# A change to a kernel

A Trainium2 kernel in Tile. Each change is traced through the code before it is run; then its result is given, and at the end why.

## The inputs

From the reference program:

~~~python
D_MODEL = 1024
BATCH = 1
SEQ = 1024
DEPTH = 1
PLE_DIM = 256
N_DIFF_HEADS = 8
DIFF_HEAD_DIM = 64
DIFF_V_DIM = 2 * DIFF_HEAD_DIM
N_RET_HEADS = 4
RET_KEY_DIM = 128
RET_VAL_DIM = 2 * RET_KEY_DIM
D_FF = 4 * D_MODEL
Q_BLOCK = 128
RET_CHUNK = 128
EPS = 1e-6
DIFF_QK_W = N_DIFF_HEADS * 2 * DIFF_HEAD_DIM
DIFF_V_W = N_DIFF_HEADS * DIFF_V_DIM
RET_QK_W = N_RET_HEADS * RET_KEY_DIM
RET_V_W = N_RET_HEADS * RET_VAL_DIM
IN_SPLITS = (DIFF_QK_W, DIFF_QK_W, DIFF_V_W,
             RET_QK_W, RET_QK_W, RET_V_W, RET_V_W,
             D_MODEL, D_MODEL)
D_IN = sum(IN_SPLITS)
kernel_name = "hybrid_diffattn_retention_gated_block"
_drawn_inputs = setup_inputs
def setup_inputs(seed: int = 0) -> dict:
    key = jax.random.key(seed)
    ks = jax.random.split(key, 24)
    f32 = jnp.float32
    nrm = lambda k, shape, s: (jax.random.normal(k, shape, f32) * s)
    gain = lambda k, shape: 1.0 + 0.02 * jax.random.normal(k, shape, f32)
    L = DEPTH
    return {
        "x": nrm(ks[0], (BATCH, SEQ, D_MODEL), 1.0),
        "p": nrm(ks[1], (DEPTH, BATCH, SEQ, PLE_DIM), 1.0),
        "g_mix": gain(ks[2], (L, D_MODEL)),
        "w_in": nrm(ks[3], (L, D_MODEL, D_IN), D_MODEL ** -0.5),
        "lam_q1": nrm(ks[4], (L, DIFF_HEAD_DIM), 0.1),
        "lam_k1": nrm(ks[5], (L, DIFF_HEAD_DIM), 0.1),
        "lam_q2": nrm(ks[6], (L, DIFF_HEAD_DIM), 0.1),
        "lam_k2": nrm(ks[7], (L, DIFF_HEAD_DIM), 0.1),
        "g_diff_sub": gain(ks[8], (L, DIFF_V_DIM)),
        "g_ret_sub": gain(ks[9], (L, N_RET_HEADS, RET_VAL_DIM)),
        "w_branch_diff": nrm(ks[10], (L, DIFF_V_W, D_MODEL), DIFF_V_W ** -0.5),
        "w_branch_ret": nrm(ks[11], (L, RET_V_W, D_MODEL), RET_V_W ** -0.5),
        "w_out": nrm(ks[12], (L, D_MODEL, D_MODEL), D_MODEL ** -0.5),
        "g_mlp": gain(ks[13], (L, D_MODEL)),
        "w_ff1": nrm(ks[14], (L, D_MODEL, D_FF), D_MODEL ** -0.5),
        "w_ff2": nrm(ks[15], (L, D_FF, D_MODEL), D_FF ** -0.5),
        "g_ple": gain(ks[16], (L, D_MODEL)),
        "w_ple_gate": nrm(ks[17], (L, D_MODEL, D_MODEL), D_MODEL ** -0.5),
        "w_ple": nrm(ks[18], (L, PLE_DIM, D_MODEL), PLE_DIM ** -0.5),
        "g_final": gain(ks[19], (D_MODEL,)),
    }
def setup_inputs(seed=0):
    import zlib
    import numpy as np
    out = dict(_drawn_inputs(seed))
    spreads = {}
    factors = {'g_mix': 2.93,
     'lam_k1': 4.391,
     'lam_q2': 4.605,
     'g_diff_sub': 178.721,
     'g_ret_sub': 75.953,
     'g_mlp': 10.022,
     'g_ple': 200.0,
     'g_final': 22.994,
     'p': 8.0,
     'w_ple_gate': 8.0,
     'w_ple': 8.0}
    for name, (base, spread) in spreads.items():
        noise = np.random.default_rng([zlib.crc32(name.encode()), seed]).standard_normal(out[name].shape)
        drawn = base * np.exp(spread * noise) if base else spread * noise
        out[name] = __import__('jax').numpy.asarray(drawn.astype(out[name].dtype))
    for name, factor in factors.items():
        out[name] = (out[name] * factor).astype(out[name].dtype)
    return out
~~~

## The kernel

This version passes the check below. Parts that the changes do not touch are left out, as marked.

~~~python
import math
from contextlib import ExitStack
import numpy as np
import concourse.bass as bass
import concourse.tile as tile
from concourse import mybir
from concourse._compat import with_exitstack
F32 = mybir.dt.float32
F32R = mybir.dt.float32r
AF = mybir.ActivationFunctionType
ALU = mybir.AluOpType
AX = mybir.AxisListType
PSUM = bass.MemoryType.PSUM
DRAM = bass.MemoryType.DRAM
P = 128
S = 1024
D = 1024
KT = D // P
ST = S // P
HALF = 512
HA = 8
HR = 4
DV = 256
DFF = 4096
DPLE = 256
EPS = 1e-6
LAM_INIT = 0.8 - 0.6 * math.exp(0.0)
C_QA, C_KA, C_VA, C_QR, C_KR, C_VR, C_GR, C_GA, C_GG = (
    0, 1024, 2048, 3072, 3584, 4096, 5120, 6144, 7168)
GAMMA = [1.0 - 2.0 ** (-5.0 - h) for h in range(HR)]
MASKED = -1e30
PLAN = ((2, 2, 2, 2, 2, 2, 2, 2),) * HA
LAST = 4
RET_FILL = (1, 4)
BANKS = {"mm": 2, "qk": 3, "sm": 2, "po": 1}
def shape_constants():
    ident = np.eye(P, dtype=np.float32)
# ... lines 38 to 52 left out
def block_kernel(ctx: ExitStack, tc: tile.TileContext, t):
    nc = tc.nc
    count = [0]
    def uid(s):
        count[0] += 1
        return f"{s}_{count[0]}"
    big = ctx.enter_context(tc.tile_pool(name="big", bufs=1))
    small = ctx.enter_context(tc.tile_pool(name="small", bufs=1))
    pp = ctx.enter_context(tc.tile_pool(name="pp", bufs=2, space=PSUM))
    dram = ctx.enter_context(tc.tile_pool(name="dram", bufs=1, space=DRAM))
    def slot(tag, dt=F32, shape=(P, 2048), bufs=1):
        return big.tile(list(shape), dt, name=uid(tag), tag=tag, bufs=bufs)
    def bank(tag="mm"):
        return pp.tile([P, HALF], F32, name=uid(tag), tag=tag, bufs=BANKS[tag])
    def spill(name, *shape):
        return dram.tile([P, *shape], F32, name=name)
    def move(out, in_):
        nc.sync.dma_start(out=out.bitcast(F32), in_=in_.bitcast(F32))
    a21_d = spill("a21_d", 2, 4, HALF)
    qk_d = spill("qk_d", HA, 2, 2, S)
    va_d = spill("va_d", 2, ST, D)
    vr_d = spill("vr_d", 2, ST, D)
    qr_d = spill("qr_d", HR, 2, S)
    sg_d = spill("sg_d", KT, S)
    pe_d = spill("pe_d", ST, D)
    yr_d = spill("yr_d", 2, KT, S)
    mr_d = spill("mr_d", KT, S)
    ya_d = spill("ya_d", KT, S)
    gt_d = spill("gt_d", 16, S)
    x1_d = spill("x1_d", ST, D)
    u_d = spill("u_d", 7, DFF // 256, HALF)
    ident = small.tile([P, P], F32, name="ident")
    eps = small.tile([P, 1], F32, name="eps")
    mhalf = small.tile([P, 8], F32, name="mhalf")
    ones = small.tile([P, P], F32R, name="ones")
    gple = small.tile([P, KT], F32, name="gple")
    gret = small.tile([P, KT], F32, name="gret")
    gdif = small.tile([P, 1], F32, name="gdif")
    lam2 = small.tile([P, 4], F32, name="lam2")
    neglam = small.tile([P, 1], F32, name="neglam")
    def stat(n=1):
        return small.tile([P, 8], F32, name=uid("stat"), tag="stat", bufs=16)[:, 0:n]
    def split(src, hi, lo, scale=None):
        if scale is None:
            nc.scalar.copy(out=hi, in_=src)
            nc.vector.tensor_tensor(out=lo, in0=src, in1=hi.bitcast(F32), op=ALU.subtract)
        else:
            nc.scalar.activation(out=hi, in_=src, func=AF.Copy, scale=scale)
            nc.vector.scalar_tensor_tensor(
                out=lo, in0=src, scalar=scale, in1=hi.bitcast(F32), op0=ALU.mult, op1=ALU.subtract)
    def load_w(sources, tags=None):
        hi = slot(tags[0], F32R) if tags else slot("wh", F32R, bufs=2)
        lo = slot(tags[1], F32R) if tags else slot("wl", F32R, bufs=2)
        for i, src in enumerate(sources):
            raw = raw_tile()
            nc.sync.dma_start(out=raw.rearrange("p (a n) -> p a n", n=src.shape[-1]), in_=src)
            c = slice(i * 1024, (i + 1) * 1024)
            split(raw, hi[:, c], lo[:, c])
        return hi, lo
    def raw_tile():
        return slot("raw", F32, (P, 1024), bufs=3)
    def w_block(w, c0, n, k0, k1):
        return w[k0 * P:k1 * P, c0:c0 + n].rearrange("(kt p) n -> p kt n", p=P)
    def load_cols(w, c0):
        f = lambda a: a.rearrange("p (kt n) -> p kt n", n=256)
        hi, lo = load_w([w_block(w, c0, 256, 0, 4), w_block(w, c0, 256, 4, 8)])
        return f(hi), f(lo)
    def load_quad(w, quad, n0, tags=None):
        f = lambda a: a.rearrange("p (k n) -> p k n", k=4)
        hi, lo = load_w([w_block(w, n0, HALF, quad * 4 + k, quad * 4 + k + 2) for k in (0, 2)], tags)
        return f(hi), f(lo)
    def load_pair(w, r0, tags=None):
        f = lambda a: a.rearrange("p (k n) -> p k n", k=2)
        hi, lo = load_w([w_block(w, 0, D, r0 // P + k, r0 // P + k + 1) for k in (0, 1)], tags)
        return f(hi), f(lo)
    def act_tiles(tags, n=2):
        out = []
        it = iter(tags)
        for half in range(n):
            row = []
            for quad in range(2):
                hi = slot(next(it), F32R).rearrange("p (k s) -> p k s", k=4)
                lo = slot(next(it), F32R).rearrange("p (k s) -> p k s", k=4)
                row.append((hi, lo))
            out.append(row)
        return out
    def act_at(act, half, kt):
        hi, lo = act[half][kt // 4]
        return hi[:, kt % 4, :], lo[:, kt % 4, :]
    def t_steps(act, half, wh, wl, evac):
        ps = bank()
        for kt in range(KT):
            ah, al = act_at(act, half, kt)
            nc.tensor.matmul(out=ps, lhsT=wh(kt), rhs=ah, start=(kt == 0), stop=False)
            nc.tensor.matmul(out=ps, lhsT=wh(kt), rhs=al, start=False, stop=False)
            nc.tensor.matmul(out=ps, lhsT=wl(kt), rhs=ah, start=False, stop=(kt == KT - 1))
            if kt == KT - 1:
                evac(ps)
            if kt % 2:
                yield
    def n_steps(act, st, wh, wl, ps):
        half, o = st // 4, (st % 4) * P
        for kt in range(KT):
            ah, al = act_at(act, half, kt)
            ah, al = ah[:, o:o + P], al[:, o:o + P]
            nc.tensor.matmul(out=ps, lhsT=ah, rhs=wh(kt), start=(kt == 0), stop=False)
            nc.tensor.matmul(out=ps, lhsT=ah, rhs=wl(kt), start=False, stop=False)
            nc.tensor.matmul(out=ps, lhsT=al, rhs=wh(kt), start=False, stop=(kt == KT - 1))
            if kt % 4 == 3:
                yield
    def run(steps):
        for _ in steps:
            pass
    queue = []
    def fill(n):
        while n > 0 and queue:
            try:
                next(queue[0])
                n -= 1
            except StopIteration:
                queue.pop(0)
    def drain():
        fill(1 << 30)
    def rstd_of(ss, n):
        w = ss.shape[1]
        ms = stat(w)
        nc.vector.tensor_scalar(out=ms, in0=ss, scalar1=1.0 / n, scalar2=EPS, op0=ALU.mult, op1=ALU.add)
        r = stat(w)
        nc.gpsimd.tensor_tensor(out=r, in0=ms, in1=mhalf[:, 0:w], op=ALU.pow)
        return r
    def norm_rows(x, xn):
        ss = stat()
        nc.scalar.activation(out=xn, in_=x, func=AF.Square, accum_out=ss)
        r = rstd_of(ss, D)
        nc.vector.tensor_scalar(out=xn, in0=x, scalar1=r, scalar2=None, op0=ALU.mult)
    def norm_turn(xn, gcol, act, half, kts):
        for kt in kts:
            ps = bank("sm")
            for j in range(4):
                nc.tensor.transpose(out=ps[:, j * P:(j + 1) * P],
                                    in_=xn(half * 4 + j)[:, kt * P:(kt + 1) * P], identity=ident)
            hi, lo = act_at(act, half, kt)
            split(ps, hi, lo, scale=gcol[:, kt:kt + 1])
    def halves(tags):
        tiles = [slot(s).rearrange("p (a d) -> p a d", a=2) for s in tags]
        return lambda st: tiles[st // 2][:, st % 2, :]
    def hs(half):
        return slice(half * HALF, (half + 1) * HALF)
    def op_tiles(*tags):
        return [slot(s, F32R).rearrange("p (k s) -> p k s", k=4) for s in tags]
    def unit_prep(w, ca, cb, raw_tag, tt_tag, tags):
        raw = slot(raw_tag)
        for n, c0 in enumerate((ca, cb)):
# ... lines 206 to 209 left out
        def pair(tag, src):
            g = slot(tag, F32R, bufs=2 if tag[0] == "w" else 1).rearrange("p (c m) -> p c m", c=2)
            split(src, g[:, 0, :], g[:, 1, :])
            g = g.rearrange("p c (o k n) -> p c o k n", o=2, n=P)
            return [(g[:, 0, o], g[:, 1, o]) for o in range(2)]
        def sub(out, x, y):
            nc.vector.tensor_tensor(out=out, in0=x, in1=y, op=ALU.subtract)
# ... lines 217 to 232 left out
    def product(ps, w, a, first):
        for k in range(4):
            for n, (x, y) in enumerate(((w[0], a[0]), (w[0], a[1]), (w[1], a[0]))):
                nc.tensor.matmul(out=ps, lhsT=x[:, k, :], rhs=y[:, k, :], start=(first and k == 0 and n == 0),
                                 stop=(k == 3 and n == 2), skip_group_check=True)
    def product_n(ps, a, i, w, first):
        cs = slice(i * P, (i + 1) * P)
        for k in range(4):
            for n, (x, y) in enumerate(((a[0], w[0]), (a[0], w[1]), (a[1], w[0]))):
                nc.tensor.matmul(out=ps, lhsT=x[:, k, cs], rhs=y[:, k, :], start=(first and k == 0 and n == 0),
                                 stop=(k == 3 and n == 2), skip_group_check=True)
    def add(out, x, y, op=ALU.add, eng=None):
        (eng or nc.vector).tensor_tensor(out=out, in0=x, in1=y, op=op)
# ... lines 246 to 264 left out
    w_in = t["w_in"][0]
    T_TAGS = [f"T{i}" for i in range(8)]
# ... lines 267 to 270 left out
    xrow = {}
    def load_x0(st):
        xrow[st] = raw_tile()
        nc.sync.dma_start(out=xrow[st], in_=x_d[st * P:(st + 1) * P, :])
    def wide(tag):
        return slot(tag).rearrange("p (k n) -> p k n", k=4)
    def load_b(tag, c0, k0):
        b = wide(tag)
        for k in (0, 2):
            nc.sync.dma_start(out=b[:, k:k + 2, :], in_=w_block(w_in, c0, HALF, k0 + k, k0 + k + 2))
        return b
    def split_b(b):
        hi, lo = [slot(s, F32R, bufs=2).rearrange("p (k n) -> p k n", k=4) for s in ("wh", "wl")]
        for k in (0, 2):
            split(b[k // 2] if isinstance(b, list) else b[:, k:k + 2, :], hi[:, k:k + 2, :], lo[:, k:k + 2, :])
        return hi, lo
    load_x0(0)
    nc.sync.dma_start(out=gbc, in_=t["g_mix"].broadcast_to([P, D]))
    b11 = load_b("S0", C_VA, 0)
    load_x0(1)
    pn = slot("T6").rearrange("p (c e) -> p c e", e=DPLE)
    nc.sync.dma_start(out=pn, in_=t["p"][0, 0].rearrange("(c p) e -> p c e", p=P))
    b21 = load_b("S1", C_VA, 4)
    wp = slot("T7")
    nc.sync.dma_start(out=wp.rearrange("p (k n) -> p k n", k=2), in_=w_block(t["w_ple"][0], 0, D, 0, 2))
    load_x0(2)
    a11, a12 = op_tiles("T0", "T1"), op_tiles("T2", "T3")
    f11, f12 = wide("T4"), wide("T5")
    junk = slot("S3").rearrange("p (a d) -> p a d", a=2)
    def norm_row(st):
        x = xrow[st]
        ss = stat()
        nc.scalar.activation(out=junk[:, st % 2, :], in_=x, func=AF.Square, accum_out=ss)
        r = rstd_of(ss, D)
        nc.vector.scalar_tensor_tensor(out=x, in0=x, scalar=r, in1=gbc, op0=ALU.mult, op1=ALU.mult)
    def row_turned(st):
        x = xrow.pop(st)
        pt = []
        for quad in range(2):
            ps = bank("sm").rearrange("p (k s) -> p k s", s=P)
            for k in range(4):
                kt = quad * 4 + k
                nc.tensor.transpose(out=ps[:, k, :], in_=x[:, kt * P:(kt + 1) * P], identity=ident)
            pt.append(ps)
        if st + 3 < ST:
            load_x0(st + 3)
        return pt
    def first_half(st):
        cs = slice(st * P, (st + 1) * P)
        norm_row(st)
        for ps, f, (hi, lo) in zip(row_turned(st), (f11, f12), (a11, a12)):
            split(ps, hi[:, :, cs], lo[:, :, cs])
            nc.scalar.copy(out=f[:, :, cs], in_=ps)
    def second_half(st):
        cs = slice((st - 4) * P, (st - 3) * P)
        pt = row_turned(st)
        def small512(tag, bufs=1, dt=F32):
            return slot(tag, dt, (P, HALF), bufs=bufs).rearrange("p (k s) -> p k s", s=P)
        def put(f, op):
            split(f, op[0][:, :, cs], op[1][:, :, cs])
        f21, f1 = small512("o"), small512("sq")
        nc.scalar.copy(out=f21, in_=pt[0])
        add(f1, pt[1], f21)
        put(f1, s1)
        put(pt[1], a22)
        add(f1, f1, f11[:, :, cs], ALU.subtract)
        put(f1, s2o)
        add(f11[:, :, cs], f11[:, :, cs], f21, ALU.subtract, nc.gpsimd)
        add(f12[:, :, cs], f12[:, :, cs], f1, ALU.subtract, nc.gpsimd)
        hi, lo = small512("Ga", 2, F32R), small512("Ga", 2, F32R)
        split(f21, hi, lo)
        for i, d in enumerate((hi, lo)):
            move(a21_d[:, i, :, cs], d)
    def pe_steps():
        wph, wpl = [slot(s, F32R).rearrange("p (k n) -> p k n", k=2) for s in ("S10", "S11")]
        pT = [slot(s, F32R).rearrange("p (k s) -> p k s", k=2) for s in ("S6", "S9")]
        w = wp.rearrange("p (k n) -> p k n", k=2)
        for k in range(2):
            split(w[:, k, :], wph[:, k, :], wpl[:, k, :])
        for half in range(2):
            for k in range(2):
                pt = bank("sm")
                for j in range(4):
                    nc.tensor.transpose(out=pt[:, j * P:(j + 1) * P],
                                        in_=pn[:, half * 4 + j, k * P:(k + 1) * P], identity=ident)
                split(pt, pT[0][:, k, hs(half)], pT[1][:, k, hs(half)])
        yield
        for st in range(ST):
            ss_ = slice(st * P, (st + 1) * P)
            for n0 in (0, HALF):
                pe = bank("qk")
                mm = [(a[:, k, ss_], w[:, k, n0:n0 + HALF]) for k in range(2)
                      for a, w in ((pT[0], wph), (pT[0], wpl), (pT[1], wph))]
                for i, (l, r) in enumerate(mm):
                    nc.tensor.matmul(out=pe, lhsT=l, rhs=r, start=(i == 0), stop=(i == len(mm) - 1))
                o = slot("Ga", F32, (P, HALF), bufs=2)
                nc.scalar.copy(out=o, in_=pe)
                nc.sync.dma_start(out=pe_d[:, st, n0:n0 + HALF], in_=o)
                yield
    def v_spill(d, st, c0, src, f=None):
        if f is None:
            g = slot("s2", F32R, (P, 1024)).rearrange("p (a n) -> p a n", a=2)
            split(src, g[:, 0, :], g[:, 1, :])
            move(d[:, :, st, c0:c0 + HALF], g)
            return
        hi = slot(("o", "sq")[st % 2], F32R, (P, HALF))
        split(f, hi, f.bitcast(F32R))
        for i, g in enumerate((hi, f.bitcast(F32R))):
            move(d[:, i, st, c0:c0 + HALF], g)
    def v_first(ps, p1, i, w, d=None):
        if d is None:
            product_n(ps, a11, i, w, True)
            nc.scalar.copy(out=p1[:, i, :], in_=ps)
        else:
            product_n(ps, a12, i, w, False)
            v_spill(d, i, 0, ps)
    def v_prep(c0):
        b11, b12 = load_b("S0", c0, 0), load_b("S1", c0 + HALF, 0)
        b22 = [raw_tile().rearrange("p (k n) -> p k n", k=2) for _ in range(2)]
        for i in range(2):
            nc.sync.dma_start(out=b22[i], in_=w_block(w_in, c0 + HALF, HALF, 4 + 2 * i, 6 + 2 * i))
        yield
        add(b11, b12, b11, ALU.subtract)
        yield split_b(b11)
        t2 = wide("T5")
        for i in range(2):
            ks = slice(2 * i, 2 * i + 2)
            add(t2[:, ks], b22[i], b11[:, ks], ALU.subtract)
        yield split_b(t2)
        b21 = load_b("S0", c0, 4)
        yield split_b(b22)
        for i in range(2):
            ks = slice(2 * i, 2 * i + 2)
            add(b12[:, ks], b22[i], b12[:, ks], ALU.subtract)
        yield split_b(b12)
        add(b21, b21, t2, ALU.subtract)
        yield split_b(b21)
    def v_rest(d, p1, prep, after):
# ... lines 409 to 422 left out
        w, nw = nw, next(prep)
        def out(st, c0, ps, x):
            f = slot("Ga", F32, (P, HALF), bufs=2)
            add(f, ps, x)
            v_spill(d, st, c0, None, f)
        for i in range(4):
            ps = bank()
            product_n(ps, s4, i, w, True)
            out(i, HALF, ps, u4[:, i, :])
        w, nw = nw, next(prep)
        for i in range(4):
            product_n(chains[i], s3, i, w, False)
# ... lines 435 to 439 left out
    for _ in range(2):
        warm = bank("sm")
        for j in range(12):
            nc.tensor.transpose(out=warm[:, j % 4 * P:(j % 4 + 1) * P], in_=ident, identity=ident)
    first_half(0)
    w11 = split_b(b11)
    queue.append(pe_steps())
    p1a = wide("S2")
    pb = {}
    def va_first(i):
        pb[i] = bank()
        v_first(pb[i], p1a, i, w11)
    first_half(1)
    va_first(0)
    w21 = split_b(b21)
    fill(3)
    v_first(pb[0], p1a, 0, w21, va_d)
    first_half(2)
    va_first(1)
    fill(3)
    v_first(pb[1], p1a, 1, w21, va_d)
    first_half(3)
    b11, b21 = load_b("S0", C_VR, 0), load_b("S1", C_VR, 4)
    va_first(2)
    fill(2)
    va_first(3)
    fill(2)
    v_first(pb[2], p1a, 2, w21, va_d)
    a22, s1, s2o = op_tiles("T6", "T7"), op_tiles("S7", "S8"), op_tiles("S4", "S5")
    norm_row(4)
    second_half(4)
    w11 = split_b(b11)
    v_first(pb[3], p1a, 3, w21, va_d)
    fill(3)
    for st in (5, 6, 7):
        norm_row(st)
    second_half(5)
    p1r = wide("S3")
    w21 = split_b(b21)
    va = v_prep(C_VA)
    for i in range(0, 4, 2):
        ps = [bank(), bank()]
        for j in range(2):
            v_first(ps[j], p1r, i + j, w11)
        fill(1)
        second_half(6 + i // 2)
        for j in range(2):
            v_first(ps[j], p1r, i + j, w21, vr_d)
        fill(1)
    drain()
    next(va)
    s3, s4 = op_tiles("S6", "S9"), op_tiles("S10", "S11")
    for f, (hi, lo) in ((f12, s4), (f11, s3)):
        for k in range(0, 4, 2):
            split(f[:, k:k + 2, :], hi[:, k:k + 2, :], lo[:, k:k + 2, :])
    vr = v_prep(C_VR)
    v_rest(va_d, p1a, va, lambda: next(vr))
    def att_put(h):
        stage = [slot(s, F32R).rearrange("p (c s) -> p c s", c=2) for s in ("T4", "T5")]
        def put(n, half, src):
            g = stage[n][:, :, hs(half)]
            split(src, g[:, 0, :], g[:, 1, :], scale=None if n else 0.125)
            move(qk_d[:, h, n, :, hs(half)], g)
        return put
    def plain_put(d, func):
        def put(n, half, src):
            dst = src
            if (n, half) == (0, 1):
                dst = slot("Ga", F32, (P, HALF), bufs=2)
                nc.scalar.activation(out=dst, in_=src, func=func or AF.Copy)
            elif func:
                nc.scalar.activation(out=dst, in_=src, func=func)
            nc.sync.dma_start(out=d[:, n, hs(half)], in_=dst)
        return put
# ... lines 514 to 521 left out
    def in_prep(n):
        return unit_prep(w_in, *units[n][0:2], ("S1", "S0")[n % 2], "S3", ("S2", "wh", "wl"))
# ... lines 524 to 528 left out
    for n, (_, _, putter) in enumerate(units):
# ... lines 530 to 532 left out
        pa, pb, pc = bank(), bank("qk"), bank("qk")
# ... lines 534 to 537 left out
        nc.scalar.copy(out=p1, in_=pa)
# ... lines 539 to 543 left out
        nc.scalar.copy(out=u2, in_=pa)
        product(pc, now["t1"], s1, True)
        nc.scalar.copy(out=p5, in_=pc)
# ... lines 547 to 552 left out
        put(1, 0, u2)
        next(nxt, None)
        product(pa, now["t4"], a22, False)
        put(0, 1, pa)
        next(nxt, None)
        if n == HA + 1:
            a21 = op_tiles("T4", "T5")
            for i in range(2):
                move(a21[i], a21_d[:, i])
    hT = [[a11, a12], [a21, a22]]
    def cols_steps(act, w, c0, evac):
        wh, wl = load_cols(w, c0)
        for half in range(2):
            for u in range(2):
                yield from t_steps(act, half, lambda kt: wh[:, kt, u * P:(u + 1) * P],
                                   lambda kt: wl[:, kt, u * P:(u + 1) * P], lambda ps: evac(u, half, ps))
    def gate_steps(g, func):
        def evac(u, half, ps):
            o = slot("Ga", F32, (P, HALF), bufs=2)
            nc.scalar.activation(out=o, in_=ps, func=func)
            nc.sync.dma_start(out=gt_d[:, 2 * g + u, hs(half)], in_=o)
        return cols_steps(hT, w_in, C_GA + g * 256, evac)
    def bc4(a):
        return a[:, None, :].broadcast_to([P, 4, P])
    rtab = {}
    def ret_qk(h):
        if h % 2 == 0:
            rtab[h // 2] = slot("s2", F32, (P, 1024))[:, 0:768].rearrange("p (h c n) -> p h c n", h=2, n=P)
            nc.sync.dma_start(out=rtab[h // 2], in_=t["ret_tab"][:, h:h + 2])
        tmp = slot("S2").rearrange("p (a s) -> p a s", a=2)
        nc.sync.dma_start(out=tmp, in_=qr_d[:, h])
        yield tmp
        out = []
        for a in (1, 0):
            nc.vector.tensor_tensor(
                out=tmp[:, a].rearrange("p (c n) -> p c n", n=P), in0=tmp[:, a].rearrange("p (c n) -> p c n", n=P),
                in1=rtab[h // 2][:, h % 2, a, :][:, None, :].broadcast_to([P, ST, P]), op=ALU.mult)
            d = slot(("S0", "S1")[a], F32R).rearrange("p (a s) -> p a s", a=2)
            for half in range(2):
                split(tmp[:, a, hs(half)], d[:, 0, hs(half)], d[:, 1, hs(half)])
            out.append(d)
        yield out[1], out[0]
    def ret_kn(tmp):
        kn = slot("S3", F32R).rearrange("p (a c k) -> p a c k", a=2, k=P)
        for half in range(2):
            pt = bank("sm").rearrange("p (c k) -> p c k", k=P)
            for j in range(4):
                c = half * 4 + j
                nc.tensor.transpose(out=pt[:, j, :], in_=tmp[:, 1, c * P:(c + 1) * P], identity=ident)
            split(pt, kn[:, 0, half * 4:half * 4 + 4, :], kn[:, 1, half * 4:half * 4 + 4, :])
        return kn
    def ret_v(h):
        v = [slot(s, F32R).rearrange("p (c e) -> p c e", e=DV) for s in (("S4", "S5"), ("S10", "S11"))[h % 2]]
        for i in range(2):
            move(v[i], vr_d[:, i, :, h * DV:(h + 1) * DV])
        return v
    def ret_sg(h):
        sg = slot("S6").rearrange("p (e s) -> p e s", e=2)
        nc.sync.dma_start(out=sg, in_=sg_d[:, 2 * h:2 * h + 2, :])
        return sg
    PASSES = ((0, 0), (0, 1), (1, 0))
    def ret_scores(h, qd, kd):
        sT = slot("S7", F32R).rearrange("p (a c n) -> p a c n", a=2, n=P)
        s8 = slot("S8")
        st_f = s8[:, 0:S].rearrange("p (c n) -> p c n", n=P)
        for half in range(2):
            ps = bank("sm").rearrange("p (c n) -> p c n", n=P)
            four = slice(half * 4, half * 4 + 4)
            for j in range(4):
                cs = slice((half * 4 + j) * P, (half * 4 + j + 1) * P)
                for i, (x, y) in enumerate(PASSES):
                    nc.tensor.matmul(out=ps[:, j, :], lhsT=kd[:, x, cs], rhs=qd[:, y, cs],
                                     start=(i == 0), stop=(i == 2))
            nc.vector.tensor_tensor(out=st_f[:, four, :], in0=ps, in1=bc4(rtab[h // 2][:, h % 2, 2, :]), op=ALU.mult)
            split(st_f[:, four, :], sT[:, 0, four, :], sT[:, 1, four, :])
        return sT, s8[:, S:S + 2 * DV].rearrange("p (a e) -> p a e", a=2)
    def ret_chain(h, qd, kn, v, sT, rfs):
# ... lines 630 to 633 left out
        def update(c):
            up = bank("sm")[:, 0:DV]
            for i, (x, y) in enumerate(PASSES):
                nc.tensor.matmul(out=up, lhsT=kn[:, x, c, :], rhs=v[y][:, c, :], start=(i == 0), stop=(i == 2))
            new = rfs[:, c % 2, :]
            if c == 0:
                nc.vector.tensor_copy(out=new, in_=up)
            else:
                nc.vector.scalar_tensor_tensor(out=new, in0=rfs[:, (c - 1) % 2, :], scalar=gc, in1=up,
                                               op0=ALU.mult, op1=ALU.add)
            split(new, rsp[:, 0, c % 2, :], rsp[:, 1, c % 2, :])
        update(0)
        for c in range(ST):
# ... lines 647 to 650 left out
            if c > 0:
                mm += [(qd[:, x, cs], rsp[:, y, (c - 1) % 2, :]) for x, y in PASSES]
            for i, (l, r) in enumerate(mm):
                nc.tensor.matmul(out=ps[:, c % 2, :], lhsT=l, rhs=r, start=(i == 0), stop=(i == len(mm) - 1))
            if 0 < c + 1 < ST - 1:
                update(c + 1)
            nc.scalar.activation(out=yn[:, c, :], in_=ps[:, c % 2, :], func=AF.Square, accum_out=ss[:, c:c + 1])
            nc.vector.tensor_copy(out=yn[:, c, :], in_=ps[:, c % 2, :])
            fill(RET_FILL[0])
        r = rstd_of(ss, DV)
        for c in range(ST):
            nc.vector.tensor_scalar(out=yn[:, c, :], in0=yn[:, c, :], scalar1=r[:, c:c + 1], scalar2=None, op0=ALU.mult)
        return yn
    def ret_turn(h, yn, sg):
        for e in range(2):
            for half in range(2):
                pt = bank("sm")
                for j in range(4):
                    nc.tensor.transpose(out=pt[:, j * P:(j + 1) * P],
                                        in_=yn[:, half * 4 + j, e * P:(e + 1) * P], identity=ident)
                f = slot("o", F32, (P, HALF))
                nc.vector.scalar_tensor_tensor(out=f, in0=pt, scalar=gret[:, h * 2 + e:h * 2 + e + 1],
                                               in1=sg[:, e, hs(half)], op0=ALU.mult, op1=ALU.mult)
                hi = slot("sq", F32R, (P, HALF))
                split(f, hi, f.bitcast(F32R))
                for i, d in enumerate((hi, f.bitcast(F32R))):
                    move(yr_d[:, i, h * 2 + e, hs(half)], d)
    B64 = (slice(0, 64), slice(64, 128))
    def att_load(h):
        qs, kh, kl = [slot(s, F32R).rearrange("p (c s) -> p c s", c=2)
                      for s in (("S1", "S2", "S4"), ("S9", "S10", "S11"))[h % 2]]
        for c in range(2):
            for d in range(2):
                move(qs[B64[d], c, :], qk_d[B64[c], h, 0, int(c != d), :])
                move(kh[B64[d], c, :], qk_d[B64[c], h, 1, 0, :])
                move(kl[B64[d], c, :], qk_d[B64[c], h, 1, 1, :])
        v = slot(("S5", "S0")[h % 2], F32R).rearrange("p (a c e) -> p a c e", a=2, e=P)
        for i in range(2):
            move(v[:, i], va_d[:, i, :, h * P:(h + 1) * P])
        qkh[h], vhl[h] = (qs, kh, kl), (v[:, 0], v[:, 1])
    qkh, vhl, probs, turned, po = {}, {}, {}, {}, {}
# ... lines 692 to 725 left out
    def turn(b):
        i, g = b % ST, b // 2
        if b % 2 == 0:
            turned[g] = [slot(s, F32R).rearrange("p (k q) -> p k q", q=256) for s in ("S7", "S8")]
        ath, atl = turned[g]
        q = slice(b % 2 * P, b % 2 * P + P)
        for k0 in range(0, i + 1, 4):
            n = min(4, i + 1 - k0)
            tp = bank("sm").rearrange("p (k q) -> p k q", q=P)[:, 0:n, :]
            for k in range(n):
                nc.tensor.transpose(out=tp[:, k, :], in_=probs[b][:, (k0 + k) * P:(k0 + k + 1) * P], identity=ident)
            split(tp, ath[:, k0:k0 + n, q], atl[:, k0:k0 + n, q])
# ... lines 738 to 750 left out
    def squares(j):
        o = slot("o", F32, (P, HALF))
        sq = slot("sq", F32, (P, HALF))
        nc.scalar.copy(out=o, in_=po[j])
        nc.scalar.activation(out=sq, in_=po[j], func=AF.Square)
        s2 = slot("s2", F32R, (P, 1024)).rearrange("p (a q) -> p a q", a=2)
        split(sq, s2[:, 0, :], s2[:, 1, :])
        return j, o, sq, s2
    def finish(j, o, rt, s2):
        pm = bank("sm")
        nc.tensor.matmul(out=pm, lhsT=ones, rhs=s2[:, 0, :], start=True, stop=False)
        nc.tensor.matmul(out=pm, lhsT=ones, rhs=s2[:, 1, :], start=False, stop=True)
        nc.scalar.activation(out=rt, in_=pm, func=AF.Sqrt, bias=eps)
        for k in range(4):
            nc.vector.reciprocal(out=rt[:, k * P:(k + 1) * P], in_=rt[:, k * P:(k + 1) * P])
        nc.vector.scalar_tensor_tensor(out=o, in0=o, scalar=gdif, in1=rt, op0=ALU.mult, op1=ALU.mult)
        nc.sync.dma_start(out=ya_d[:, j // 2, hs(j % 2)], in_=o)
    def att_tile(b, n):
        if b + 1 < HA * ST:
            scores(b + 1)
        late = None
        if b % 2 == 0 and b:
            weigh(b // 2 - 1)
            if b % 4 == 0:
                late = squares(b // 4 - 1)
        fill(n)
        if b < HA * ST:
            turn(b)
        if late:
            finish(*late)
    gates = iter((4, 5, 6, 7, 0, 1, 2, 3))
    v, sg, qk = ret_v(0), ret_sg(0), ret_qk(0)
    tmp = next(qk)
    qd, kd = next(qk)
    for h in range(HR):
        queue.append(gate_steps(next(gates), AF.Sigmoid))
        if h == 0:
            fill(4)
        kn = ret_kn(tmp)
        sT, rfs = ret_scores(h, qd, kd)
        if h + 1 < HR:
            v1, qk = ret_v(h + 1), ret_qk(h + 1)
            tmp = next(qk)
        else:
            att_load(0)
        yn = ret_chain(h, qd, kn, v, sT, rfs)
        if h + 1 < HR:
            qd, kd = next(qk)
            v = v1
        fill(RET_FILL[1])
        ret_turn(h, yn, sg)
        if h + 1 < HR:
            sg = ret_sg(h + 1)
        drain()
    def reload(src, act, half):
        for k in range(0, KT, 2):
            raw = raw_tile().rearrange("p (k s) -> p k s", k=2)
            nc.sync.dma_start(out=raw, in_=src[:, k:k + 2, hs(half)])
            split(raw, *[a[:, k % 4:k % 4 + 2, :] for a in act[half][k // 4]])
    def branch_steps(act, w, g, finish, load):
        def evac(u, half, ps):
            nt = 2 * g + u
            finish(nt, half, ps, *load(nt, half))
        return cols_steps(act, w, g * 256, evac)
    def load_r(nt, half):
        sg = slot("Ga", F32, (P, HALF), bufs=2)
        nc.sync.dma_start(out=sg, in_=gt_d[:, 8 + nt, hs(half)])
        return sg,
    def fin_r(nt, half, ps, sg):
        nc.vector.tensor_tensor(out=sg, in0=ps, in1=sg, op=ALU.mult)
        nc.sync.dma_start(out=mr_d[:, nt, hs(half)], in_=sg)
    yr = []
    def reload_yr():
        yr.extend(act_tiles(T_TAGS))
        for half in range(2):
            for quad in range(2):
                for i in range(2):
                    move(yr[half][quad][i], yr_d[:, i, quad * 4:quad * 4 + 4, hs(half)])
        yield
# ... lines 830 to 846 left out
    ya.extend(act_tiles(["S3", "S6", "S7", "S8"], 1))
    reload(ya_d, ya, 1)
    mixed = act_tiles(T_TAGS)
    def load_a(nt, half):
        sg, m = slot("Ga", F32, (P, HALF), bufs=2), slot(("o", "sq")[half], F32, (P, HALF))
        nc.sync.dma_start(out=sg, in_=gt_d[:, nt, hs(half)])
        nc.sync.dma_start(out=m, in_=mr_d[:, nt, hs(half)])
        nc.scalar.activation(out=sg, in_=sg, func=AF.Sigmoid)
        return sg, m
    def fin_a(nt, half, ps, sg, m):
        nc.vector.tensor_tensor(out=sg, in0=ps, in1=sg, op=ALU.mult)
        nc.vector.tensor_tensor(out=sg, in0=sg, in1=m, op=ALU.add)
        split(sg, *act_at(mixed, half, nt))
    for g in range(4):
        run(branch_steps(ya, t["w_branch_diff"][0], g, fin_a, load_a))
    SIDE = ("S5", "S8", "S10", "S11")
    w_out = t["w_out"][0]
    wq = [load_quad(w_out, quad, 0) for quad in range(2)]
    for st in range(ST):
        xa = slot("Ga", F32, (P, HALF), bufs=2)
        nc.sync.dma_start(out=xa, in_=x_d[st * P:(st + 1) * P, 0:HALF])
        ps = bank()
# ... lines 869 to 874 left out
    a11, a12 = op_tiles("S0", "S1"), op_tiles("S2", "S9")
    f11, f12 = [slot(s).rearrange("p (k s) -> p k s", k=4) for s in ("S3", "S4")]
    for st in range(ST):
# ... lines 878 to 880 left out
        ps = bank()
# ... lines 882 to 891 left out
        pt = []
# ... lines 893 to 907 left out
            s4 = op_tiles("S6", "S7")
        def small512(tag, bufs=1):
            return slot(tag, F32, (P, HALF), bufs=bufs).rearrange("p (k s) -> p k s", s=P)
        def put(f, op):
            split(f, op[0][:, :, cs], op[1][:, :, cs])
        f21, f1, f2 = small512("o"), small512("sq"), small512("Ga", 2)
        nc.scalar.copy(out=f21, in_=pt[0])
# ... lines 915 to 923 left out
    UNITS = DFF // 256
    w1, w2 = t["w_ff1"][0], t["w_ff2"][0]
    def relu2(c):
        nc.vector.scalar_tensor_tensor(out=c, in0=c, scalar=0.0, in1=c, op0=ALU.max, op1=ALU.mult)
    def ff1_prep(u):
        return unit_prep(w1, u * P, DFF // 2 + u * P, ("T4", "T5")[u % 2], "T6", ("T7", "S3", "S4"))
# ... lines 930 to 937 left out
        def add(out, x, y, op=ALU.add):
            nc.vector.tensor_tensor(out=out, in0=x, in1=y, op=op)
        pa, pb, pc = bank(), bank("qk"), bank("qk")
# ... lines 941 to 944 left out
        nc.scalar.copy(out=p1, in_=pa)
# ... lines 946 to 950 left out
        nc.scalar.copy(out=u2, in_=pa)
        product(pc, now["t1"], s1, True)
        nc.scalar.copy(out=p5, in_=pc)
# ... lines 954 to 973 left out
    for st in range(ST):
# ... lines 975 to 977 left out
    def w2_load(out, block, g):
        r0 = (block // 2) * (DFF // 2) + g * 256
        nc.sync.dma_start(out=out.rearrange("p (k n) -> p k n", k=2),
                          in_=w_block(w2, (block % 2) * HALF, HALF, r0 // P, r0 // P + 2))
    B11, B12, B21, B22 = range(4)
    PAIRS = (
# ... lines 984 to 988 left out
    def w2_bank(i):
        return bank(("mm", "mm", "qk", "qk", "qk", "sm", "sm", "po")[i])
    def quarter(q, i):
        return xs((q // 2) * 4 + i)[:, (q % 2) * HALF:(q % 2 + 1) * HALF]
    def put_quarters(ps, goals, i):
        for q, sign in goals:
            x = quarter(q, i)
            nc.vector.tensor_tensor(out=x, in0=x, in1=ps, op=ALU.add if sign > 0 else ALU.subtract)
    def w2_products(banks, a, b, g):
        for i, ps in enumerate(banks):
            m, st = i // 4, i % 4
            for k in range(2):
                for n, (x, y) in enumerate(((0, 0), (0, 1), (1, 0))):
                    nc.tensor.matmul(out=ps, lhsT=a[x][:, m, k, st * P:(st + 1) * P], rhs=b[y][:, m, k, :],
                                     start=(g == 0 and k == 0 and n == 0), stop=(g == 7 and k == 1 and n == 2))
# ... lines 1004 to 1028 left out
    def xn(st):
        if st // 2 not in xnt:
            xnt[st // 2] = slot(SIDE[st // 2]).rearrange("p (a d) -> p a d", a=2)
        return xnt[st // 2][:, st % 2, :]
    banks = [w2_bank(i) for i in (2, 3, 4, 7)]
    for g in range(8):
        ra = slot(("s2", "Gb")[g % 2], F32, (P, 1024))
        rb = slot(("S10", "S11")[g % 2])
        nc.sync.dma_start(out=ra.rearrange("p (k s) -> p k s", k=2), in_=u_d[:, 5, 2 * g:2 * g + 2, :])
        for j in range(2):
            w2_load(rb[:, j * 1024:(j + 1) * 1024], (B11, B12)[j], g)
        nc.vector.tensor_tensor(out=rb[:, 0:1024], in0=rb[:, 0:1024], in1=rb[:, 1024:2048], op=ALU.add)
        ha, hb = [slot(s, F32R).rearrange("p (c m) -> p c m", c=2) for s in (("T4", "T5"), ("T6", "T7"))[g % 2]]
        split(ra, ha[:, 0, :], ha[:, 1, :])
        split(rb[:, 0:1024], hb[:, 0, :], hb[:, 1, :])
        w2_products(banks, (v4(ha[:, 0, :]), v4(ha[:, 1, :])), (v4(hb[:, 0, :]), v4(hb[:, 1, :])), g)
        if g == 0:
            for st in range(4):
                norm_rows(xs(st), xn(st))
        if 2 <= g < 6:
            norm_turn(xn, gple, h3T, 0, range(2 * g - 4, 2 * g - 2))
    for i in range(4):
        put_quarters(banks[i], ((3, 1),), i)
    h3T += act_tiles(T_TAGS[4:8], 1)
    for st in range(4, ST):
        norm_rows(xs(st), xn(st))
    gfin = slot("Gb", F32, (P, D))
    nc.sync.dma_start(out=gfin, in_=t["g_final"].unsqueeze(0).broadcast_to([P, D]))
    ss_a = stat(8)
    for n0 in (0, HALF):
        wq = [load_quad(t["w_ple_gate"][0], quad, n0, SIDE[2 * quad:2 * quad + 2] if n0 else None) for quad in range(2)]
        for st in range(ST):
            ss_ = slice(st * P, (st + 1) * P)
            pe = slot(("o", "sq")[st % 2], F32, (P, HALF))
            nc.sync.dma_start(out=pe, in_=pe_d[:, st, n0:n0 + HALF])
            ps = bank()
            run(n_steps(h3T, st, lambda kt: wq[kt // 4][0][:, kt % 4, :], lambda kt: wq[kt // 4][1][:, kt % 4, :], ps))
            if n0 == 0 and st < 2:
                norm_turn(xn, gple, h3T, 1, range(st * 4, st * 4 + 4))
            sg = slot("Ga", F32, (P, HALF), bufs=2)
            nc.scalar.activation(out=sg, in_=ps, func=AF.Sigmoid)
            nc.vector.tensor_tensor(out=sg, in0=pe, in1=sg, op=ALU.mult)
            xa = xs(st)[:, n0:n0 + HALF]
            nc.vector.tensor_tensor(out=xa, in0=sg, in1=xa, op=ALU.add)
            ss = ss_a[:, st:st + 1] if n0 == 0 else stat()
            nc.scalar.activation(out=sg, in_=xa, func=AF.Square, accum_out=ss)
            nc.vector.tensor_tensor(out=xa, in0=xa, in1=gfin[:, n0:n0 + HALF], op=ALU.mult)
            if n0 == 0:
                nc.vector.tensor_scalar(out=ss, in0=ss, scalar1=1.0 / D, scalar2=EPS, op0=ALU.mult, op1=ALU.add)
                continue
# ... lines 1079 to 1087 left out
_INS = ["x", "p", "g_mix", "w_in", "lam_q1", "lam_k1", "lam_q2", "lam_k2", "g_diff_sub", "g_ret_sub",
        "w_branch_diff", "w_branch_ret", "w_out", "g_mlp", "w_ff1", "w_ff2", "g_ple", "w_ple_gate",
        "w_ple", "g_final"]
def kernel(**inputs):
# ... lines 1092 to 1097 left out
    for name, a in given.items():
        arrays[f"in_{name}"] = a
        t[name] = nc.dram_tensor(f"in_{name}", a.shape, mybir.dt.from_np(a.dtype), kind="ExternalInput").ap()
    t["out"] = nc.dram_tensor("out_0", (1, S, D), F32, kind="ExternalOutput").ap()
# ... lines 1102 to 1106 left out
~~~

## The check

Each version is built for the chip and then run in the instruction-level simulator with its race detector on. The run must end, and the outputs must be finite and agree with the reference within bounds. A version can fail by a data race, a semaphore race, a deadlock, NaN or inf, wrong values, a read of memory that it has not written, or a refusal by the build. The simulator fills memory that was never written with NaN and refuses most reads of bytes that still belong to an earlier tile. Tile gives a tile its slot at its first write; tiles of one tag take their slots in the order in which the code first writes them, while other ready work may be reordered; a deadlock over slots is found when the kernel is built.

## Change 1, to the kernel above

~~~diff
--- before.py
+++ after.py
@@ -74,7 +74,6 @@
     vr_d = spill("vr_d", 2, ST, D)
     qr_d = spill("qr_d", HR, 2, S)
     sg_d = spill("sg_d", KT, S)
-    pe_d = spill("pe_d", ST, D)
     yr_d = spill("yr_d", 2, KT, S)
     mr_d = spill("mr_d", KT, S)
     ya_d = spill("ya_d", KT, S)
@@ -288,12 +287,8 @@
     nc.sync.dma_start(out=gbc, in_=t["g_mix"].broadcast_to([P, D]))
     b11 = load_b("S0", C_VA, 0)
     load_x0(1)
-    pn = slot("T6").rearrange("p (c e) -> p c e", e=DPLE)
-    nc.sync.dma_start(out=pn, in_=t["p"][0, 0].rearrange("(c p) e -> p c e", p=P))
+    load_x0(2)
     b21 = load_b("S1", C_VA, 4)
-    wp = slot("T7")
-    nc.sync.dma_start(out=wp.rearrange("p (k n) -> p k n", k=2), in_=w_block(t["w_ple"][0], 0, D, 0, 2))
-    load_x0(2)
     a11, a12 = op_tiles("T0", "T1"), op_tiles("T2", "T3")
     f11, f12 = wide("T4"), wide("T5")
     junk = slot("S3").rearrange("p (a d) -> p a d", a=2)
@@ -341,32 +336,25 @@
         split(f21, hi, lo)
         for i, d in enumerate((hi, lo)):
             move(a21_d[:, i, :, cs], d)
-    def pe_steps():
-        wph, wpl = [slot(s, F32R).rearrange("p (k n) -> p k n", k=2) for s in ("S10", "S11")]
-        pT = [slot(s, F32R).rearrange("p (k s) -> p k s", k=2) for s in ("S6", "S9")]
-        w = wp.rearrange("p (k n) -> p k n", k=2)
-        for k in range(2):
-            split(w[:, k, :], wph[:, k, :], wpl[:, k, :])
-        for half in range(2):
-            for k in range(2):
-                pt = bank("sm")
-                for j in range(4):
-                    nc.tensor.transpose(out=pt[:, j * P:(j + 1) * P],
-                                        in_=pn[:, half * 4 + j, k * P:(k + 1) * P], identity=ident)
-                split(pt, pT[0][:, k, hs(half)], pT[1][:, k, hs(half)])
+    def early_gate(g, raw_tag, tags):
+        raw = slot(raw_tag)
+        w = [slot(s, F32R).rearrange("p (kt n) -> p kt n", n=256) for s in tags]
+        for i in range(2):
+            c = slice(i * 1024, (i + 1) * 1024)
+            nc.sync.dma_start(out=raw[:, c].rearrange("p (kt n) -> p kt n", n=256),
+                              in_=w_block(w_in, C_GA + g * 256, 256, 4 * i, 4 * i + 4))
         yield
-        for st in range(ST):
-            ss_ = slice(st * P, (st + 1) * P)
-            for n0 in (0, HALF):
-                pe = bank("qk")
-                mm = [(a[:, k, ss_], w[:, k, n0:n0 + HALF]) for k in range(2)
-                      for a, w in ((pT[0], wph), (pT[0], wpl), (pT[1], wph))]
-                for i, (l, r) in enumerate(mm):
-                    nc.tensor.matmul(out=pe, lhsT=l, rhs=r, start=(i == 0), stop=(i == len(mm) - 1))
-                o = slot("Ga", F32, (P, HALF), bufs=2)
-                nc.scalar.copy(out=o, in_=pe)
-                nc.sync.dma_start(out=pe_d[:, st, n0:n0 + HALF], in_=o)
-                yield
+        for i in range(2):
+            split(raw[:, i * 1024:(i + 1) * 1024].rearrange("p (kt n) -> p kt n", n=256),
+                  *[a[:, 4 * i:4 * i + 4, :] for a in w])
+        for u in range(2):
+            yield from t_steps([[a11, a12]], 0, lambda kt: w[0][:, kt, u * P:(u + 1) * P],
+                               lambda kt: w[1][:, kt, u * P:(u + 1) * P],
+                               lambda ps: gate_out(2 * g + u, 0, AF.Sigmoid, ps))
+    def gate_out(unit, half, func, ps):
+        o = slot("Ga", F32, (P, HALF), bufs=2)
+        nc.scalar.activation(out=o, in_=ps, func=func)
+        nc.sync.dma_start(out=gt_d[:, unit, hs(half)], in_=o)
     def v_spill(d, st, c0, src, f=None):
         if f is None:
             g = slot("s2", F32R, (P, 1024)).rearrange("p (a n) -> p a n", a=2)
@@ -443,16 +431,19 @@
             nc.tensor.transpose(out=warm[:, j % 4 * P:(j % 4 + 1) * P], in_=ident, identity=ident)
     first_half(0)
     w11 = split_b(b11)
-    queue.append(pe_steps())
+    early = [early_gate(4, "T6", ("S6", "S9")), early_gate(5, "T7", ("S10", "S11"))]
+    for g in early:
+        next(g)
+        queue.append(g)
     p1a = wide("S2")
     pb = {}
     def va_first(i):
-        pb[i] = bank()
+        pb[i] = bank(("qk", "qk", "qk", "po")[i])
         v_first(pb[i], p1a, i, w11)
     first_half(1)
     va_first(0)
     w21 = split_b(b21)
-    fill(3)
+    fill(2)
     v_first(pb[0], p1a, 0, w21, va_d)
     first_half(2)
     va_first(1)
@@ -478,7 +469,7 @@
     w21 = split_b(b21)
     va = v_prep(C_VA)
     for i in range(0, 4, 2):
-        ps = [bank(), bank()]
+        ps = [bank(("qk", "qk", "qk", "po")[i + j]) for j in range(2)]
         for j in range(2):
             v_first(ps[j], p1r, i + j, w11)
         fill(1)
@@ -560,18 +551,14 @@
             for i in range(2):
                 move(a21[i], a21_d[:, i])
     hT = [[a11, a12], [a21, a22]]
-    def cols_steps(act, w, c0, evac):
+    def cols_steps(act, w, c0, evac, halves=(0, 1)):
         wh, wl = load_cols(w, c0)
-        for half in range(2):
+        for half in halves:
             for u in range(2):
                 yield from t_steps(act, half, lambda kt: wh[:, kt, u * P:(u + 1) * P],
                                    lambda kt: wl[:, kt, u * P:(u + 1) * P], lambda ps: evac(u, half, ps))
-    def gate_steps(g, func):
-        def evac(u, half, ps):
-            o = slot("Ga", F32, (P, HALF), bufs=2)
-            nc.scalar.activation(out=o, in_=ps, func=func)
-            nc.sync.dma_start(out=gt_d[:, 2 * g + u, hs(half)], in_=o)
-        return cols_steps(hT, w_in, C_GA + g * 256, evac)
+    def gate_steps(g, func, halves=(0, 1)):
+        return cols_steps(hT, w_in, C_GA + g * 256, lambda u, half, ps: gate_out(2 * g + u, half, func, ps), halves)
     def bc4(a):
         return a[:, None, :].broadcast_to([P, 4, P])
     rtab = {}
@@ -663,17 +650,17 @@
         return yn
     def ret_turn(h, yn, sg):
         for e in range(2):
+            his = slot("Gb", F32R, (P, 1024)).rearrange("p (a s) -> p a s", a=2)
             for half in range(2):
                 pt = bank("sm")
                 for j in range(4):
                     nc.tensor.transpose(out=pt[:, j * P:(j + 1) * P],
                                         in_=yn[:, half * 4 + j, e * P:(e + 1) * P], identity=ident)
-                f = slot("o", F32, (P, HALF))
+                f = slot(("o", "sq")[half], F32, (P, HALF))
                 nc.vector.scalar_tensor_tensor(out=f, in0=pt, scalar=gret[:, h * 2 + e:h * 2 + e + 1],
                                                in1=sg[:, e, hs(half)], op0=ALU.mult, op1=ALU.mult)
-                hi = slot("sq", F32R, (P, HALF))
-                split(f, hi, f.bitcast(F32R))
-                for i, d in enumerate((hi, f.bitcast(F32R))):
+                split(f, his[:, half, :], f.bitcast(F32R))
+                for i, d in enumerate((his[:, half, :], f.bitcast(F32R))):
                     move(yr_d[:, i, h * 2 + e, hs(half)], d)
     B64 = (slice(0, 64), slice(64, 128))
     def att_load(h):
@@ -778,14 +765,15 @@
             turn(b)
         if late:
             finish(*late)
-    gates = iter((4, 5, 6, 7, 0, 1, 2, 3))
+    for g in (4, 5, 6, 7):
+        queue.append(gate_steps(g, AF.Sigmoid, (1,) if g < 6 else (0, 1)))
+    gates = iter((0, 1, 2, 3))
     v, sg, qk = ret_v(0), ret_sg(0), ret_qk(0)
     tmp = next(qk)
     qd, kd = next(qk)
     for h in range(HR):
-        queue.append(gate_steps(next(gates), AF.Sigmoid))
         if h == 0:
-            fill(4)
+            fill(2)
         kn = ret_kn(tmp)
         sT, rfs = ret_scores(h, qd, kd)
         if h + 1 < HR:
@@ -801,7 +789,7 @@
         ret_turn(h, yn, sg)
         if h + 1 < HR:
             sg = ret_sg(h + 1)
-        drain()
+    drain()
     def reload(src, act, half):
         for k in range(0, KT, 2):
             raw = raw_tile().rearrange("p (k s) -> p k s", k=2)
@@ -1045,6 +1033,19 @@
         if g == 0:
             for st in range(4):
                 norm_rows(xs(st), xn(st))
+        if g == 1:
+            pT = [slot(s, F32R).rearrange("p (k s) -> p k s", k=2) for s in ("S9", "S2")]
+            p_d = t["p"][0, 0].rearrange("(c p) e -> p c e", p=P)
+            for half in range(2):
+                pn = raw_tile().rearrange("p (c e) -> p c e", e=DPLE)
+                nc.sync.dma_start(out=pn, in_=p_d[:, half * 4:half * 4 + 4, :])
+                for k in range(2):
+                    pt = bank("sm")
+                    for j in range(4):
+                        nc.tensor.transpose(out=pt[:, j * P:(j + 1) * P],
+                                            in_=pn[:, j, k * P:(k + 1) * P], identity=ident)
+                    split(pt, pT[0][:, k, hs(half)], pT[1][:, k, hs(half)])
+            wph, wpl = load_pair(t["w_ple"][0], 0, ("S0", "S1"))
         if 2 <= g < 6:
             norm_turn(xn, gple, h3T, 0, range(2 * g - 4, 2 * g - 2))
     for i in range(4):
@@ -1059,8 +1060,11 @@
         wq = [load_quad(t["w_ple_gate"][0], quad, n0, SIDE[2 * quad:2 * quad + 2] if n0 else None) for quad in range(2)]
         for st in range(ST):
             ss_ = slice(st * P, (st + 1) * P)
-            pe = slot(("o", "sq")[st % 2], F32, (P, HALF))
-            nc.sync.dma_start(out=pe, in_=pe_d[:, st, n0:n0 + HALF])
+            pe = bank("qk")
+            mm = [(a[:, k, ss_], w[:, k, n0:n0 + HALF]) for k in range(2)
+                  for a, w in ((pT[0], wph), (pT[0], wpl), (pT[1], wph))]
+            for i, (l, r) in enumerate(mm):
+                nc.tensor.matmul(out=pe, lhsT=l, rhs=r, start=(i == 0), stop=(i == len(mm) - 1))
             ps = bank()
             run(n_steps(h3T, st, lambda kt: wq[kt // 4][0][:, kt % 4, :], lambda kt: wq[kt // 4][1][:, kt % 4, :], ps))
             if n0 == 0 and st < 2:
~~~

### Trace

1. The diff, hunk by hunk.
 - `pe_d` leaves DRAM.
 - The prologue drops `pn` (T6) and `wp` (T7), and `load_x0(2)` moves up.
 - `pe_steps` is replaced by `early_gate(g, raw_tag, tags)` (raw T6 or T7, split weights S6/S9 or S10/S11, bank `mm`) and by `gate_out` (`Ga`, `gt_d`).
 - Two generators are primed and queued after `first_half(0)`; `va_first` moves from `mm` to `qk`/`po`; the first `fill(3)` becomes `fill(2)`.
 - The `p1r` loop moves to `qk`/`po` banks.
 - `cols_steps` and `gate_steps` gain `halves`.
 - `ret_turn` uses `his` (`Gb`) and `o`/`sq`.
 - Gates 4 to 7 are queued before the retention loop, `gates` shrinks to 0..3, and `drain()` moves after the loop.
 - The last w2 pass builds `pT` (S9, S2) and `wph`, `wpl` (S0, S1) at `g == 1`.
 - The final loop computes `pe` in a `qk` bank instead of loading it.

2. `pe_d`. Its printed writer was `pe_steps` and its printed reader the last loop; both are gone. The replacement is `pT` × `w_ple`, in the same three-pass list. The name is closed in the printed lines.

3. Weights of `early_gate`. `next(g)` runs up to the first `yield`: two DMAs fill `raw[:, 0:1024]` and `raw[:, 1024:2048]`, kt 0-3 and kt 4-7, 256 columns each. The following splits read exactly those bytes into `a[:, 4 * i:4 * i + 4, :]`, a [128, 8, 256] view of 2048 words. Tile's tracked accesses order the split after the DMA. The weight side is written before it is read.

4. The activation side: which columns of a11 and a12 do the gate's matmuls read, and who has written them? `t_steps([[a11, a12]], 0, ...)` calls `act_at`, giving `hi[:, kt % 4, :], lo[:, kt % 4, :]`, where a11's `hi` is `op_tiles`' [128, 4, 512] view. No slice is taken on s, so `nc.tensor.matmul(out=ps, lhsT=wh(kt), rhs=ah, ...)` streams all 512 columns into a whole bank. The writer is `first_half(st)`: `split(ps, hi[:, :, cs], lo[:, :, cs])` with `cs = slice(st * P, (st + 1) * P)`, so 128 columns per call. All four calls are needed before a full-width read.

5. The queue run by hand.
 - Before the first fill, the code has issued `first_half(0)` (columns 0-127) and `first_half(1)` (128-255). `queue[0]` is gate 4, already past its opening `yield`.
 - `fill(2)`, first `next`: both splits, then u = 0, kt = 0 and kt = 1, and the `if kt % 2: yield`. These six matmuls read `a11[0][:, 0:2, 0:512]` and `a11[1][:, 0:2, 0:512]`.
 - Second `next`: kt = 2 and 3, the same width.
 - Only then does the code reach `first_half(2)` (columns 256-383).
 - The next `fill(3)` takes kt 4-5 and 6-7 of u = 0, from a12, then kt 0-1 of u = 1. `evac` follows kt = 7. `first_half(3)` (384-511) comes after it.
 So columns 256-511 are unwritten at the first fill and 384-511 at the second.

6. Could the scheduler move those matmuls after `first_half(2)` and `first_half(3)`? Dependencies are tracked from the traced access history. A read traced before a write gives a write-after-read edge, so the later splits must wait for the matmuls, not the reverse. Nothing in the code makes the read wait for a write not yet traced. Could T0 to T3 hold earlier valid bytes? a11 and a12 are new tiles of `op_tiles("T0", "T1")` and `op_tiles("T2", "T3")`, first written by `first_half(0)`; columns 256-511 of these tiles have no other printed writer. Whatever lies there is either never written or an earlier tile's. The first `next` of `fill(2)` is a bad read on every schedule.

7. Why was `va_first` safe at the same place? `product_n(ps, a11, i, w, True)` takes `x[:, k, cs]` with `cs` of block i, so `va_first(0)` reads columns 0-127 only. The old `pe_steps` read `pn` and `wp` alone, so its early fills touched no activation columns. That independence went with the removed block.

8. T6 and T7 reuse. Fills before `second_half(4)` are 2 + 3 + 2 + 2 = 9 steps. Gate 4 has 2 × 4 = 8 yields, so the ninth step is gate 5's splits plus kt 0-1, which reads raw T7. `a22` takes T6 and T7 at `second_half(4)`, after both raws are consumed. S6/S9 and S10/S11 are first written as `s3`, `s4` after `drain()`. No slot cycle shows here.

9. PSUM in the prologue. Gate steps hold one `mm` bank at a time; `pb[0..2]` take three `qk` banks and `pb[3]` takes `po`. The second loop asks for qk, qk, then qk, po, each after the earlier evacuation was issued. `row_turned` uses `sm`. Per tag the buffers suffice.

10. Retention. `his` is [128, 2, 512] in `Gb`, halves written by `split` and read by `move`, each before reuse. Gates 4 and 5 run half 1 only through `hT[1] = [a21, a22]`, assembled earlier. `gate_out` covers unit `2 * g + u` and the half, so `gt_d` has half 0 from the early gates and half 1 from these. `ret_chain` is partly left out, but its printed `fill` call uses the same queue.

11. Tail. `pn` is [128, 4, 256], matching the `raw_tile` size of 1024. The held banks are `qk` × 3 and `po`, so `bank("sm")` is free for the transposes. `pe` in PSUM meets `sg` in SBUF in one VectorE multiply; the Trainium skill's PSUM page allows at most one tensor input from PSUM there, and this has one. Of `load_pair`'s tiles, S0 and S1 have earlier users partly in left-out lines, and Tile's release would order them.

12. Weighing. The slot, bank and tail places showed no failure in the printed lines. The full-width `rhs=ah` at `fill(2)`, with half the columns not yet written, happens on every schedule and early in the run. By the stated check, never-written bytes are NaN and bytes of an earlier tile are refused. The forecast is therefore a read of unwritten memory; a NaN report in the gate values is the nearest alternative label.

Verdict before the run: it reads memory that it has not written, or goes out of bounds (chance of passing: 3 in 100).

### Result

The version read memory that it had not written, or went out of bounds.

~~~text
RuntimeError: Attempt to read data for sbuf tensor T0_7_104 (id: 21) accessed memory that's partially uninitialized
~~~

## Trying a fix

Step 5 found this fault: `T0_7_104` is the T0 tile behind `a11[0]`, and `fill(2)` streams all its columns with only `cs` blocks 0 and 1 written. Every gate step must follow `first_half(3)`, while gate 5's splits still precede `second_half(4)`, which refills T7.

~~~diff
--- before.py
+++ after.py
@@ -444,16 +444,14 @@
     va_first(0)
     w21 = split_b(b21)
-    fill(2)
     v_first(pb[0], p1a, 0, w21, va_d)
     first_half(2)
     va_first(1)
-    fill(3)
     v_first(pb[1], p1a, 1, w21, va_d)
     first_half(3)
     b11, b21 = load_b("S0", C_VR, 0), load_b("S1", C_VR, 4)
     va_first(2)
-    fill(2)
+    fill(5)
     va_first(3)
-    fill(2)
+    fill(4)
     v_first(pb[2], p1a, 2, w21, va_d)
     a22, s1, s2o = op_tiles("T6", "T7"), op_tiles("S7", "S8"), op_tiles("S4", "S5")
~~~

The first gate matmul now follows all four column writes. Nine steps still run before `second_half(4)`: eight finish gate 4, and the ninth splits gate 5's raw tile out of T7 before `a22` needs the slot. Bank and `Ga` counts stay as they were. The remaining risk is a second fault hidden by this one, most likely in the tail, where S0, S1, S2 and S9 have users in left-out lines. Chance of passing: 83 in 100.

The patched version passed the check.

The run confirms that the gate reads follow their column writes and that slots and banks suffice, the tail's included; it was not on a chip. The patch cures the fault, giving up five filler steps before `first_half(3)`. "Every gate step must follow" is too wide: each opening `next(g)` reads no activations and stays earlier. Nor does this run show that gate 5's splits need to precede `second_half(4)`. No other printed place shows the slip.

## Why change 1 failed

A matmul may read a tile only over the bytes written by calls already traced: Tile orders a read before a write traced later, so no schedule repairs it. The rule comes from Tile's order and the stated check. Before the change `pe_steps` read nothing of a11 or a12. A chip would be harmed too (not run): columns 256-511 of gate unit 8 and 384-511 of unit 9 would hold sums that include leftover bytes.

The trace in hindsight. Steps 4 and 5 decided it, and their counts hold. The message settles step 6's open alternative: the bytes were uninitialized, rather than held by an earlier tile, and no NaN came first.

Step 8's total of nine steps before `second_half(4)` still holds in the patched version, now as 5 + 4. Step 10 leaned on the partly left-out `ret_chain`, and step 11's account of S0 and S1 on left-out lines. The patched version reached both places and passed, so no second fault was hidden there.

To carry over. When filler work is swapped at existing `fill` points, list the tiles the new generator reads and their full width, then check at each `fill` which column blocks have been issued.
